# A change to a kernel

A Trainium2 kernel in raw Bass. Each change is traced through the code before it is run; then its result is given, and at the end why.

## The inputs

From the reference program:

~~~python
D_MODEL = 1024
BATCH = 1
SEQ = 256
DEPTH = 1
GRID_W = 64
CTX_LEN = 256
EPS = 1e-6
GROUP_DIM = 64
CONV_GROUPS = 4
CONV_W = CONV_GROUPS * GROUP_DIM
CONV_K = 3
SGU_GROUPS = 4
SGU_W = SGU_GROUPS * GROUP_DIM
CHUNK = 128
NA_HEADS = 8
NA_HEAD_DIM = GROUP_DIM
NA_W = NA_HEADS * NA_HEAD_DIM
NA_KH = 8
NA_KW = 16
MIX_W = CONV_W + SGU_W + NA_W
IN_W = 3 * CONV_W + 2 * SGU_W + 3 * NA_W
PEER_HEADS = 8
PEER_NKEYS = 128
PEER_N = PEER_NKEYS * PEER_NKEYS
PEER_DKEY = 256
PEER_TOPK = 16
TOKEN_BLOCK = 128
kernel_name = "hybrid_conv_sgu_natten_peer_dit"
_drawn_inputs = setup_inputs
def setup_inputs(seed: int = 0) -> dict:
    key = jax.random.key(seed)
    ks = jax.random.split(key, 21)
    D = D_MODEL
    def nrm(k, shape, s):
        return jax.random.normal(k, shape, jnp.float32) * s
    return {
        "x": nrm(ks[0], (BATCH, SEQ, D), 1.0),
        "c": nrm(ks[1], (BATCH, D), 1.0),
        "ctx": nrm(ks[2], (BATCH, CTX_LEN, D), 1.0),
        "c_ctx": nrm(ks[3], (D,), 1.0),
        "ada_w": nrm(ks[4], (DEPTH, D, 6 * D), 0.5 * D ** -0.5),
        "ada_b": nrm(ks[5], (DEPTH, 6 * D), 0.02),
        "norm1_g": 1.0 + nrm(ks[6], (DEPTH, D), 0.05),
        "w_in": nrm(ks[7], (DEPTH, D, IN_W), D ** -0.5),
        "conv_w": nrm(ks[8], (DEPTH, CONV_K, CONV_W), CONV_K ** -0.5),
        "sgu_w": nrm(ks[9], (DEPTH, SGU_GROUPS, CHUNK, CHUNK), CHUNK ** -0.5),
        "sgu_b": 1.0 + nrm(ks[10], (DEPTH, SGU_GROUPS, CHUNK), 0.1),
        "sgu_norm_g": 1.0 + nrm(ks[11], (DEPTH, SGU_W), 0.05),
        "na_rpb": nrm(ks[12], (DEPTH, NA_HEADS, 2 * NA_KH - 1, 2 * NA_KW - 1), 0.2),
        "out_norm_g": 1.0 + nrm(ks[13], (DEPTH, MIX_W), 0.05),
        "w_out": nrm(ks[14], (DEPTH, MIX_W, D), MIX_W ** -0.5),
        "norm2_g": 1.0 + nrm(ks[15], (DEPTH, D), 0.05),
        "peer_wq": nrm(ks[16], (DEPTH, D, PEER_HEADS * PEER_DKEY), D ** -0.5),
        "peer_subkeys": nrm(ks[17], (DEPTH, PEER_HEADS, 2, PEER_NKEYS, PEER_DKEY // 2), (PEER_DKEY // 2) ** -0.5),
        "peer_u": nrm(ks[18], (DEPTH, PEER_N, D), D ** -0.5),
        "peer_v": nrm(ks[19], (DEPTH, PEER_N, D), 0.5),
        "final_norm_g": 1.0 + nrm(ks[20], (D,), 0.05),
    }
def setup_inputs(seed=0):
    import zlib
    import numpy as np
    out = dict(_drawn_inputs(seed))
    spreads = {}
    factors = {'sgu_b': 4.66, 'sgu_norm_g': 6.662, 'na_rpb': 4.662, 'out_norm_g': 2.932, 'norm2_g': 2.743}
    for name, (base, spread) in spreads.items():
        noise = np.random.default_rng([zlib.crc32(name.encode()), seed]).standard_normal(out[name].shape)
        drawn = base * np.exp(spread * noise) if base else spread * noise
        out[name] = __import__('jax').numpy.asarray(drawn.astype(out[name].dtype))
    for name, factor in factors.items():
        out[name] = (out[name] * factor).astype(out[name].dtype)
    return out
~~~

## The kernel

This version passes the check below. Parts that the changes do not touch are left out, as marked.

~~~python
from contextlib import ExitStack
import concourse.bass as bass
from concourse import mybir
F32 = mybir.dt.float32
F32R = mybir.dt.float32r
U32 = mybir.dt.uint32
ALU = mybir.AluOpType
ACT = mybir.ActivationFunctionType
AX = mybir.AxisListType
P = 128
D = 1024
KD = D // P
T = 256
TB = T // P
CTX = 256
KEYS = T + CTX
HEADS, HD = 8, 64
CONV_T = 2
SGU_G = 4
EPS = 1e-6
PH = 8
NK = 128
TOPK = 16
LISTS = 2 * PH
BLK = 256
RING = 4
SIDE = 2
AHEAD = 4
NEG = -1.0e30
LOWEST = -3.0e38
SLOTS = 8
BANKS = 4
CHUNKS = NK
GT = 4
SUB = 32
SUBS = 3
ND = T - SUB * SUBS
ND1 = ND - P
ROWS = PH // 4 * TOPK
DOTS = SUBS * ROWS
GROUPS = ND // GT
MERGE = CHUNKS - GROUPS
A_AT = 8192
SCRATCH = (24576 - A_AT) // ND
EXP_AT = 56
TURN_AT = 72
EARLY = 32
GATHER = 4
WIDE_GATHER = 8
LATE = GROUPS - 1
OUT_BANKS = ((4, 3), (5, 3), (6, 2))
assert A_AT + CHUNKS * ND <= 28672 and EXP_AT < TURN_AT < MERGE
COL_C = 0
COL_ADA_B = COL_C + 2 * KD
COL_N1 = COL_ADA_B + 6 * KD
COL_N2 = COL_N1 + KD
COL_OG = COL_N2 + KD
COL_CONV = COL_OG + KD
COLS = COL_CONV + 3 * CONV_T
SH1, SC1, G1, SH2, SC2, G2 = range(6)
W_IN_BLOCKS = 11
OWN = (("w_in", 4), ("w_in", 3))
def schedule():
    steps = [("x_squares", 0)]
    behind = []
    splits = []
    def ada(b):
        steps.append(("ada", b))
        behind.append(b)
    def turn():
        if behind:
            b = behind.pop(0)
            steps.append(("spread" if b // 4 == G2 else "column", b))
    for i in range(4):
        ada(4 * SC1 + i)
        if i == 0:
            steps.append(("stat1", 0))
        ada(4 * SH1 + i)
        turn()
        turn()
        if i == 0:
            steps += [("split", n) for n in range(len(OWN))]
        steps.append(("scaled_h", i))
        if i:
            steps.append(("in_part", i - 1))
    steps += [("split", len(OWN)), ("in_part", 3)]
    later = [4 * s + b for s in (G1, SH2, SC2) for b in range(4)]
    for b in (4, 3, 1, 2, 0, 5, 6, 7, 8, 9, 10):
        steps.append(("w_in", b))
        splits.append(("w_in", b))
        if b == 3:
            steps.append(("ctx_squares", 0))
        if b == 2:
            steps.append(("stat1", 1))
        if b == 0:
            steps.append(("context", 0))
        if b == 4:
            steps.append(("split", len(OWN) + 1))
        elif b != 3 and len(splits) + 1 < W_IN_BLOCKS:
            steps.append(("split", len(splits) + 1))
        turn()
        turn()
        if b == 0:
            steps.append(("gating", 0))
        if b == 9:
            steps += [("squares", 0), ("squares", 1)]
        if b in (5, 6, 7):
            ada(later.pop(0))
        if b not in (3, 4, 10):
            ada(later.pop(0))
        if b == 9:
            steps += [("group", 0), ("group", 1)] + [("quarter", q) for q in range(4)]
    turn()
    ada(later.pop(0))
    splits += [("w_out", b) for b in range(4)]
    pairs = HEADS * TB // 2
    for j in range(pairs + 2):
        if j < pairs:
            steps += [("score_pair", j), ("scores", 2 * j), ("scores", 2 * j + 1)]
        if j == 0:
            turn()
        if j == pairs:
            steps.append(("out_part", 0))
        if 0 <= j - 2:
            steps.append(("attend_pair", j - 2))
        if 0 <= j - 1 < pairs:
            steps.append(("turned_pair", j - 1))
        if j == pairs:
            steps += [("group", 2), ("out_part", 1)]
        if 1 <= j <= 6:
            steps += [("quarter", 2 * j + 2), ("quarter", 2 * j + 3)]
        if 2 <= j <= 5:
            steps.append(("yn_round", j - 2))
        if 4 <= j <= 7:
            steps.append(("yn_rest", j - 4))
        if j == 6:
            steps.append(("squares", 2))
    q0 = len(splits)
    steps += [("squares", 3), ("out_part", 2), ("yn", 2), ("group", 3), ("out_part", 3), ("yn", 3)]
    steps += [("split", q0), ("split", q0 + 1), ("split", q0 + 2), ("w_out", 0), ("stat2", 0), ("x1_turned", 0)]
    ada(4 * G2)
    ada(4 * G2 + 1)
    steps.append(("split", q0 + 3))
    splits += [("w_q", b) for b in range(PH)]
    for b in range(PH):
        steps.append(("w_q", b))
        turn()
        if b == 0:
            steps.append(("keys", 0))
        if b == 0:
            steps.append(("split", q0 + 4))
        elif b >= 3 and b < 6:
            steps.append(("split", q0 + b + 2))
        if b >= 2:
            steps.append(("keys", b - 1))
        if b == 3:
            steps += [("rows_turned", n) for n in range(4)]
        if b in (4, 5):
            ada(4 * G2 + b - 2)
    turn()
    steps += [("rows_turned", n) for n in range(4, 2 * SUBS)]
    steps.append(("keys", PH - 1))
    return steps, splits
def blocks_of(steps):
    out = []
    for kind, b in steps:
        if kind == "w_out":
            out += [("w_out", n) for n in range(4)]
        elif kind in ("ada", "w_in", "w_q"):
            out.append((kind, b))
    out = [b for b in out if b not in OWN]
    for n, b in enumerate(OWN):
        out.insert(2 + n, b)
    waiting = [("ada", 4 * G2), ("ada", 4 * G2 + 1)]
    out = [b for b in out if b not in waiting]
    out_first = out.index(("w_out", 0))
    early = out[:out_first]
    side = [("ada", 4 * s + b) for s in (G1, SH2, SC2) for b in range(4)][:10]
    asked = {}
    for n, b in enumerate(early):
        mine = [m for m in early[:n] if m not in OWN and (m in side) == (b in side)]
        depth = SIDE if b in side else RING
        asked[b] = max(early.index(mine[-depth]) if b not in OWN and len(mine) >= depth else -AHEAD, n - AHEAD)
    early = sorted(early, key=lambda b: asked[b])
    out = early + out[out_first:]
    at = out.index(("w_q", RING - 1)) + 1
    out[at:at] = waiting
    first = out.index(("w_q", 0))
    second = [b for b in out[first:] if b not in waiting]
    return out, [[b for b in out if b not in second and b not in OWN and b not in side], second, side]
def row_slot(n):
    return n % GATHER if n < EARLY else (n - EARLY) % WIDE_GATHER
def row_fill(n):
    return sum(row_slot(m) == row_slot(n) for m in range(n + 1))
def bank_uses(steps):
    place, used, turn = {}, [0] * 8, [0]
    def put(name, b):
        place[name] = (b, used[b])
        used[b] += 1
    def ring(name, banks=(0, 1, 2, 3)):
        put(name, banks[turn[0] % len(banks)])
        turn[0] += 1
    sections = {SC1: 4, SH1: 5, G1: 6, SH2: 7, SC2: 6}
    for kind, n in steps:
        if kind == "stat1":
            put((kind, n), 7)
        elif kind == "w_in" and n >= 7:
            ring((kind, n, 0))
            ring((kind, n, 1))
        elif kind == "in_part":
            if n == 0:
                for m, (matrix, b) in enumerate(OWN):
                    put((matrix, b, 0), 6 + m)
        elif (kind, n) in OWN:
            pass
        elif kind == "w_in":
            ring((kind, n, 0))
        elif kind == "column" and n // 4 in (SC1, SH1):
            put(("mod_part", n), sections[n // 4])
        elif kind == "column":
            if n % 4 == 0:
                put(("mod", n // 4), sections[n // 4])
        elif kind == "score_pair":
            for e in range(2):
                put(("scores", 2 * n + e), (4, 2)[n % 2] + e)
        elif kind == "turned_pair":
            for e in range(2):
                put(("turned", 2 * n + e), 6 + e)
        elif kind == "attend_pair":
            if n % 2 == 0:
                put(("attend", n // 2), n // 2 % 2)
        elif kind == "group":
            put((kind, n), (2, 3, 0, 3)[n])
        elif kind == "out_part":
            if n in (0, 2):
                for m in (n, n + 1):
                    put(("w_out", m), 4 + m)
        elif kind == "w_out":
            pass
        elif kind == "stat2":
            put((kind, 0), 0)
        elif kind == "x1_turned":
            for j in range(4):
                put((kind, j), (1, 2, 3, 7)[j])
        elif kind in ("squares", "split", "context", "ctx_squares", "yn", "yn_round", "yn_rest", "quarter", "scores", "scaled_h", "x_squares"):
            pass
        elif kind == "keys":
            put((kind, n), 4 + n % 4)
        elif kind == "ada" and n in (4 * G2, 4 * G2 + 1):
            put((kind, n), 4 + n % 2)
        else:
            if (kind, n) == ("w_q", 0):
                turn[0] = 0
            ring((kind, n))
    return place, used
def build(nc, x_t, ctx_t, cols, rows, sgu_gain, final_gain, constants, sgu_wt, bias_mask, ada_w, w_in,
          w_out, w_q, subkeys_t, peer_u_t, peer_u, peer_v, out):
    steps, splits = schedule()
    blocks, rings = blocks_of(steps)
    place, used = bank_uses(steps)
    ring_of = {block: n for ring in rings for n, block in enumerate(ring)}
    sources = {"ada": ada_w, "w_in": w_in, "w_out": w_out, "w_q": w_q}
    v_rows = peer_v.rearrange("(a b) d -> a b d", b=NK)
    q0 = splits.index(("w_q", 0))
    def whole(n):
        return sum(kind != "w_out" for kind, _ in splits[:n + 1])
    def last_read(block_name):
        kind, b = block_name
        if kind == "w_in":
            return ("w_in", b, 1 if b >= 7 else 0)
        return ("w_out", 3) if kind == "w_out" else block_name
    with ExitStack() as stack:
        def sbuf(name, shape, dtype=F32):
            return stack.enter_context(nc.sbuf_tensor(name, shape, dtype))
        def sem(name):
            return stack.enter_context(nc.semaphore(name))
        bank = [stack.enter_context(nc.psum_tensor(f"bank{b}", [P, 512], F32)) for b in range(8)]
        with ExitStack() as views:
            def view(name, size, dtype=F32R):
                return views.enter_context(nc.sbuf_tensor(name, [P, size], dtype))
# ... lines 281 to 284 left out
            view("below_ring2", 1024)
            ring2_low = view("ring2_low", RING * KD * BLK)
            ring_low = view("ring_low", RING * KD * BLK)
        with ExitStack() as views:
            view("below_own", 8192)
            own_low = view("own_low", len(OWN) * KD * BLK)
        with ExitStack() as views:
            view("below_yn", 2048)
            yn_low = view("yn_low", KD * T)
            out_hi2 = view("out_hi2", KD * BLK)
        A = sbuf("A", [P, 32768])
        A3 = A[:, A_AT:A_AT + CHUNKS * ND].rearrange("p (c t) -> p c t", t=ND)
        at = [0]
        def part(size, start=None):
            if start is not None:
                at[0] = start
            at[0] += size
            return A[:, at[0] - size:at[0]]
        X1 = part(KD * T).rearrange("p (k t) -> p k t", k=KD)
        H = part(KD * KEYS).rearrange("p (k t) -> p k t", k=KD)
        H_lo = h_low[:, :].rearrange("p (k t) -> p k t", k=KD)
        C0 = part(KD * CTX).rearrange("p (k t) -> p k t", k=KD)
        YR = part(KD * T).rearrange("p (k t) -> p k t", k=KD)
        YS = part(KD * T).rearrange("p (k t) -> p k t", k=KD)
        cv_at = at[0]
        CV = part(6 * T).rearrange("p (k t) -> p k t", k=6)
        Z = part(CONV_T * (T + 2)).rearrange("p (k t) -> p k t", k=CONV_T)
        SU = part(2 * T).rearrange("p (k t) -> p k t", k=2)
        SV = part(TB * BLK).rearrange("p (b c) -> p b c", b=TB)
        Q = part(4 * T).rearrange("p (k t) -> p k t", k=4)
        K = part(4 * KEYS).rearrange("p (k t) -> p k t", k=4)
        V = part(4 * 512).rearrange("p (c n) -> p c n", c=4)
        PR = part(3 * KEYS).rearrange("p (b n) -> p b n", b=3)
        PT = part(3 * KEYS).rearrange("p (b c n) -> p b c n", b=3, c=4)
# ... lines 319 to 322 left out
        SVS = PT[:, 0, :, :].rearrange("p c n -> p (c n)").rearrange("p (b c) -> p b c", b=TB)
        sgb_row = PR[0:1, 0:2, :]
        g2_row = A[0:1, 12288:12288 + D]
        WR = part(RING * KD * BLK, 24576).rearrange("p (s k n) -> p s k n", s=RING, k=KD)
        own = A[:, 8192:8192 + len(OWN) * KD * BLK].rearrange("p (s k n) -> p s k n", s=len(OWN), k=KD)
        own_lo = own_low[:, :].rearrange("p (s k n) -> p s k n", s=len(OWN), k=KD)
        WR_lo = ring_low[:, :].rearrange("p (s k n) -> p s k n", s=RING, k=KD)
        WR2_lo = ring2_low[:, :].rearrange("p (s k n) -> p s k n", s=RING, k=KD)
        WR2 = A[:, 16384:24576].rearrange("p (s k n) -> p s k n", s=RING, k=KD)
        SQ = part(KD * KEYS, 15364).rearrange("p (k t) -> p k t", k=KD)
        YN = A[:, 2048:4096].rearrange("p (k t) -> p k t", k=KD)
        H2 = A[:, 4096:6144].rearrange("p (k t) -> p k t", k=KD)
        SK = A[:, 6144:8192].rearrange("p (l n) -> p l n", l=LISTS)
        QP = A[:, 8192:12288].rearrange("p (l t) -> p l t", l=LISTS)
        S = A[:, 28672:32768].rearrange("p (b l n) -> p b l n", b=TB, l=LISTS)
        BIG = A[:, 24576:26624]
# ... lines 339 to 352 left out
        BM = bias[:, :, :].rearrange("p s d -> p (s d)").rearrange("p (h b n) -> p h b n", h=HEADS, b=TB)
# ... lines 354 to 366 left out
        OT = A[:, A_AT:A_AT + KD * ND].rearrange("p (m t) -> p m t", t=ND)
# ... lines 368 to 375 left out
        weight_hi += [place_hi[n] for n in (0, 2, 3, 1, 0, 1, 0, 1)]
        hi_free = [None, None, None, splits[0]] + splits[2:W_IN_BLOCKS] + [("w_in", 10), ("w_in", 10)]
        hi_free += [None, ("scores", HEADS * TB - 1), ("scores", HEADS * TB - 1), ("w_out", 3)]
        hi_free += [("w_q", 0), ("w_q", 3), ("w_q", 4), ("w_q", 5)]
        h_hi = (h2_hi, h2_lo)
# ... lines 381 to 416 left out
        consts_in, x_in, ctx_in, cols_in, gating_in, bias_in, subkeys_in, g2_row_in = map(
            sem, ("consts_in", "x_in", "ctx_in", "cols_in", "gating_in", "bias_in", "subkeys_in", "g2_row_in"))
        own_full = [sem(f"own_full{n}") for n in range(len(OWN))]
        ring_full = [[sem(f"ring{r}_full{s}") for s in range((RING, RING, SIDE)[r])] for r in range(3)]
        bank_full = [sem(f"bank_full{b}") for b in range(8)]
        bank_free = [sem(f"bank_free{b}") for b in range(8)]
# ... lines 423 to 455 left out
        def opened(eng, name):
            b, use = place[name]
            if use:
                eng.wait_ge(bank_free[b], use)
            return bank[b]
        def full(eng, name):
            b, use = place[name]
            eng.wait_ge(bank_full[b], use + 1)
            return bank[b]
        def fill_sem(name):
            return bank_full[place[name][0]]
        def free_sem(name):
            return bank_free[place[name][0]]
        def which(block_name):
            return [block_name in ring for ring in rings].index(True)
        def raw(block_name):
            if block_name in OWN:
                return own[:, OWN.index(block_name)]
            r = which(block_name)
            return (WR, WR2, side_raw)[r][:, ring_of[block_name] % (RING, RING, SIDE)[r]]
        def low(block_name):
            if block_name in OWN:
                return own_lo[:, OWN.index(block_name)]
            return (WR_lo, WR2_lo)[which(block_name)][:, ring_of[block_name] % RING]
        def landed(eng, block_name):
            if block_name in OWN:
                eng.wait_ge(own_full[OWN.index(block_name)], 16)
            else:
                n, r = ring_of[block_name], which(block_name)
                depth = (RING, RING, SIDE)[r]
                eng.wait_ge(ring_full[r][n % depth], 16 * (n // depth + 1))
        @block.sync
        def _(sp):
            sp.dma_start(colv[:, :], cols).then_inc(cols_in, 16)
            sp.dma_start(X1, x_t).then_inc(x_in, 16)
            sp.dma_start(con[:, :], constants).then_inc(consts_in, 16)
            for n, (matrix, b) in enumerate(blocks):
                if (matrix, b) in OWN:
                    sp.dma_start(raw((matrix, b)), sources[matrix][b]).then_inc(own_full[OWN.index((matrix, b))], 16)
                else:
                    slot, r = ring_of[(matrix, b)], which((matrix, b))
                    depth = (RING, RING, SIDE)[r]
                    if slot >= depth:
                        old = place[last_read(rings[r][slot - depth])]
                        sp.wait_ge(bank_full[old[0]], old[1] + 1)
                    elif r == 1:
                        old = place[("attend", 3)]
                        sp.wait_ge(bank_full[old[0]], old[1] + 1)
                    sp.dma_start(raw((matrix, b)), sources[matrix][b]).then_inc(ring_full[r][slot % depth], 16)
                if n == 2 * RING + 2:
                    sp.dma_start(C0, ctx_t).then_inc(ctx_in, 16)
                if n == 2 * RING + 4:
                    sp.dma_start(sgb_row, rows[:, 0:2 * KEYS].rearrange("a (e n) -> a e n", e=2)).then_inc(gating_in, 16)
                    sp.dma_start(sg_gain, sgu_gain).then_inc(gating_in, 16)
                    sp.dma_start(swt, sgu_wt).then_inc(gating_in, 16)
                if (matrix, b) == ("w_q", PH - 1):
                    old, use = place[("w_q", 2)]
                    sp.wait_ge(bank_full[old], use + 1)
                    for j in range(4):
                        sp.dma_start(stage[j], peer_u_t[j]).then_inc(stage_full[j], 16)
                    old, use = place[("w_out", 3)]
                    sp.wait_ge(bank_full[old], use + 1)
                    for j in range(4, SLOTS):
                        sp.dma_start(stage[j], peer_u_t[j]).then_inc(stage_full[j], 16)
                if (matrix, b) == ("w_in", 10):
                    for last in rings[2][-SIDE:]:
                        old = place[last]
                        sp.wait_ge(bank_full[old[0]], old[1] + 1)
                    sp.dma_start(BM, bias_mask).then_inc(bias_in, 16)
                    sp.wait_ge(ctx_ready, KD)
                    sp.dma_start(SK, subkeys_t).then_inc(subkeys_in, 16)
                if (matrix, b) == ("w_q", 0):
                    sp.wait_ge(yr_ready, 1)
                    sp.dma_start(g2_row, rows[:, 2 * KEYS:]).then_inc(g2_row_in, 16)
            with sp.Fori(1, CHUNKS // SLOTS) as i:
                for j in range(SLOTS):
                    sp.wait_ge(u_read, i * SLOTS + (j + 1 - SLOTS))
                    sp.dma_start(stage[j], peer_u_t[i * SLOTS + j]).then_inc(stage_full[j], 16)
            for j in range(SLOTS):
                sp.wait_ge(u_read, CHUNKS + j + 1 - SLOTS)
                sp.dma_start(stage[j], v_rows[j]).then_inc(stage_full[j], 16)
            with sp.Fori(1, CHUNKS // SLOTS) as i:
                for j in range(0, SLOTS, 2):
                    sp.wait_ge(v_read, i * SLOTS + (j + 1 - SLOTS))
                    sp.dma_start(stage[j], v_rows[i * SLOTS + j]).then_inc(stage_full[j], 16)
            sp.wait_ge(gates_done, GROUPS)
            sp.dma_start(fin, final_gain).then_inc(fin_in, 16)
            for n in range(2 * TB):
                tb, half = n // 2, slice(n % 2 * 512, n % 2 * 512 + 512)
                sp.wait_ge(out_ready, n + 1)
                sp.dma_start(out[tb * P:(tb + 1) * P, half], x1n[:, tb, half]).then_inc(stored, 16)
            sp.wait_ge(stored, 16 * 2 * TB)
        @block.tensor
        def _(pe):
            def weights(block_name):
                landed(pe, block_name)
                return raw(block_name)
            def split_weights(block_name):
                n = splits.index(block_name)
                if n < q0 + 3:
                    pe.wait_ge(weight_split, whole(n))
                else:
                    pe.wait_ge(query_split, n - q0 - 2)
                return weight_hi[n], low(block_name)
            def contract3(o, lhs, rhs, ready=None):
                for k in range(KD):
                    if ready is not None:
                        pe.wait_ge(ready, k + 1)
                    (a_hi, a_lo), (b_hi, b_lo) = lhs(k), rhs(k)
                    pe.matmul(o, a_hi, b_hi, start=(k == 0), stop=False)
                    pe.matmul(o, a_hi, b_lo, start=False, stop=False)
                    mm = pe.matmul(o, a_lo, b_hi, start=False, stop=(k == KD - 1))
                return mm
            def contract(o, lhs, rhs, ready=None):
                for k in range(KD):
                    if ready is not None:
                        pe.wait_ge(ready, k + 1)
                    mm = pe.matmul(o, lhs(k), rhs(k), start=(k == 0), stop=(k == KD - 1))
                return mm
            def ada(b):
                o = opened(pe, ("ada", b))
                w = weights(("ada", b))
                for k in range(KD):
                    q = slice(32 * (k % 4), 32 * (k % 4) + 32)
                    mm = pe.matmul(o[q, 0:BLK], csil[:, k, :], w[:, k, :], start=(k < 4), stop=(k >= 4),
                                   tile_position=(0, 32 * (k % 4)))
                mm.then_inc(fill_sem(("ada", b)), 1)
            ada_blocks = [b for kind, b in steps if kind == "ada"]
            def column(b):
                s, n = b // 4, ada_blocks.index(b)
                early = s in (SC1, SH1)
                if early:
                    o = opened(pe, ("mod_part", b))
                else:
                    o = opened(pe, ("mod", s)) if b % 4 == 0 else bank[place[("mod", s)][0]]
                pe.wait_ge(mrow_ready, n + 1)
                for m in range(2):
                    c = 2 * (2 * (b % 4) + m)
                    mm = pe.matmul(o[:, c:c + 2], mrow[:, n % 2, m * P:(m + 1) * P], row_pick, start=True, stop=True)
                if early:
                    mm.then_inc(fill_sem(("mod_part", b)), 1)
                elif b % 4 == 3:
                    mm.then_inc(fill_sem(("mod", s)), 1)
            def spread(b):
                n, c = ada_blocks.index(b), b % 4 * BLK
                o = opened(pe, ("spread", b))
                pe.wait_ge(mrow_ready, n + 1)
                pe.wait_ge(g2_row_in, 16)
                pe.matmul(o[:, 0:BLK], row_ones, mrow[:, n % 2, :], start=True, stop=False)
                pe.matmul(o[:, 0:BLK], ones[0:1, :], g2_row[:, c:c + BLK], start=False, stop=True)\
                  .then_inc(fill_sem(("spread", b)), 1)
            def in_projection(b):
                w_hi, w_lo = split_weights(("w_in", b))
                def w(m):
                    return lambda k: (w_hi[:, k, m * P:(m + 1) * P], w_lo[:, k, m * P:(m + 1) * P])
                def all_w(k):
                    return w_hi[:, k, :], w_lo[:, k, :]
                def h(t, size=P):
                    return lambda k: (h_hi[t // T][:, k, t % T:t % T + size], H_lo[:, k, t:t + size])
                if b in (0, 1, 2, 5, 6):
                    o = opened(pe, ("w_in", b, 0))
                    for m in range(2):
                        mm = contract3(o[:, m * T:(m + 1) * T], w(m), h(0, T))
                    mm.then_inc(fill_sem(("w_in", b, 0)), 1)
                elif b in (7, 8):
                    pe.wait_ge(ctx_ready, KD)
                    for m in range(2):
                        o = opened(pe, ("w_in", b, m))
                        for t in (0, T):
                            mm = contract3(o[:, t:t + T], w(m), h(t, T))
                        mm.then_inc(fill_sem(("w_in", b, m)), 1)
                else:
                    for m in range(2):
                        o = opened(pe, ("w_in", b, m))
                        for c in range(2):
                            mm = contract3(o[:, c * BLK:(c + 1) * BLK], h((2 * m + c) * P), all_w)
                        mm.then_inc(fill_sem(("w_in", b, m)), 1)
            def in_part(i):
                (tokens_hi, tokens_lo), (dims_hi, dims_lo) = (split_weights(b) for b in OWN)
                o = [opened(pe, b + (0,)) if i == 0 else bank[place[b + (0,)][0]] for b in OWN]
                for k in (2 * i, 2 * i + 1):
                    pe.wait_ge(h_ready, k + 1)
                    for t in range(2):
# ... lines 639 to 641 left out
                        for n, (lhs, rhs) in enumerate(products):
                            mm = pe.matmul(o[0][:, t * BLK:(t + 1) * BLK], lhs, rhs, start=(k == 0 and t == 0 and n == 0),
                                           stop=(k == KD - 1 and n == 2), skip_group_check=True)
                    if k == KD - 1:
                        mm.then_inc(fill_sem(OWN[0] + (0,)), 1)
                    for m in range(2):
                        cc = slice(m * P, (m + 1) * P)
                        products = [(dims_hi[:, k, cc], h_hi[0][:, k, :]), (dims_hi[:, k, cc], H_lo[:, k, 0:T]),
                                    (dims_lo[:, k, cc], h_hi[0][:, k, :])]
                        for n, (lhs, rhs) in enumerate(products):
                            mm = pe.matmul(o[1][:, m * T:(m + 1) * T], lhs, rhs, start=(k == 0 and m == 0 and n == 0),
                                           stop=(k == KD - 1 and n == 2), skip_group_check=True)
                    if k == KD - 1:
                        mm.then_inc(fill_sem(OWN[1] + (0,)), 1)
            def gating():
                o = opened(pe, ("gating", 0))
# ... lines 658 to 683 left out
            def turned_pair(j):
                for v in (2 * j, 2 * j + 1):
                    o = opened(pe, ("turned", v))
                    pe.wait_ge(prob_ready, v + 1)
                    for c in range(4):
                        mm = pe.transpose(o[:, c * P:(c + 1) * P], probs[v % 4][:, c * P:(c + 1) * P], ident)
                    mm.then_inc(fill_sem(("turned", v)), 1)
            def attend_pair(j):
                hp, tb = j // 2, j % 2
                name = ("attend", hp)
                o = opened(pe, name) if tb == 0 else bank[place[name][0]]
                pe.wait_ge(pt_ready, 2 * j + 2)
                for c in range(4):
                    for e in range(2):
                        mm = pe.matmul(o[HD * e:HD * e + HD, tb * P:(tb + 1) * P],
                                       V[:, c, (2 * hp + e) * HD:(2 * hp + e + 1) * HD], PT[:, (2 * j + e) % 3, c, :],
                                       start=(c == 0), stop=(c == 3))
                if tb == 1:
                    mm.then_inc(fill_sem(name), 1)
            def group_sums(j):
                o = opened(pe, ("group", j))
                pe.wait_ge(ys_ready, j + 1)
                pe.matmul(o[:, :], group_ones, YS[:, 2 * j:2 * j + 2, :], start=True, stop=True)\
                  .then_inc(fill_sem(("group", j)), 1)
            def out_products(k, dims):
                w = [(weight_hi[splits.index(("w_out", b))], low(("w_out", b))) for b in range(4)]
                pe.wait_ge(yn_split, k + 1)
                for m in dims:
                    name = ("w_out", m // 2)
                    o = opened(pe, name) if k == 0 and m % 2 == 0 else bank[place[name][0]]
                    oo, cc = o[:, m % 2 * T:m % 2 * T + T], slice(m % 2 * P, m % 2 * P + P)
                    a_hi, a_lo = w[m // 2]
                    pe.matmul(oo, a_hi[:, k, cc], yn_hi[:, k, :], start=(k == 0 and m % 2 == 0), stop=False,
                              skip_group_check=True)
                    pe.matmul(oo, a_hi[:, k, cc], YN_lo[:, k, :], start=False, stop=False, skip_group_check=True)
                    mm = pe.matmul(oo, a_lo[:, k, cc], yn_hi[:, k, :], start=False, stop=(k == KD - 1),
                                   skip_group_check=True)
                    if k == KD - 1 and m % 2 == 1:
                        mm.then_inc(fill_sem(("w_out", m // 2)), 1)
            def out_part(i):
                pe.wait_ge(first_quarter_split, 4)
                pe.wait_ge(quarter_split, 12 if i >= 2 else 4)
                for k in (2 * (i % 2), 2 * (i % 2) + 1):
                    out_products(k, range(4, KD) if i >= 2 else range(4))
            def out_projection():
                for k in range(4, KD):
                    out_products(k, range(KD))
            def second_stat():
                o = opened(pe, ("stat2", 0))
                for m in range(KD):
                    if m % 2 == 0:
                        pe.wait_ge(x1s_ready, m // 2 + 1)
                    mm = pe.matmul(o[:, 0:T], ones, YS[:, m, :], start=(m == 0), stop=(m == KD - 1))
                mm.then_inc(fill_sem(("stat2", 0)), 1)
            def turned_x1():
                for j in range(4):
                    o = opened(pe, ("x1_turned", j))
                    for m in range(4):
                        mm = pe.transpose(o[:, m * P:(m + 1) * P],
                                          X1[:, 4 * (j % 2) + m, (j // 2) * P:(j // 2 + 1) * P], ident)
                    mm.then_inc(fill_sem(("x1_turned", j)), 1)
            def turned_rows(n):
                o = opened(pe, ("rows_turned", n))
                s = n // 2
                tokens = slice(ND + s * SUB, ND + (s + 1) * SUB)
                for m in range(4):
                    k = 4 * (n % 2) + m
                    for q in range(4):
                        mm = pe.matmul(o[q * SUB:(q + 1) * SUB, m * P:(m + 1) * P], H2[:, k, tokens], ident,
                                       start=True, stop=True, tile_position=(0, q * SUB))
                mm.then_inc(fill_sem(("rows_turned", n)), 1)
            def queries(b):
                w_hi, w_lo = split_weights(("w_q", b))
                o = opened(pe, ("w_q", b))
                for m in range(2):
                    mm = contract3(o[:, m * T:(m + 1) * T],
                                   lambda k: (w_hi[:, k, m * P:(m + 1) * P], w_lo[:, k, m * P:(m + 1) * P]),
                                   lambda k: (h2_hi[:, k, :], h2_lo[:, k, :]), h2_split if b == 0 and m == 0 else None)
                mm.then_inc(fill_sem(("w_q", b)), 1)
            def keys(h):
                if h == 0:
                    pe.wait_ge(subkeys_in, 16)
                o = opened(pe, ("keys", h))
                pe.wait_ge(qp_ready, h + 1)
                for tb in range(TB):
                    for l in range(2):
                        m = 2 * tb + l
                        mm = pe.matmul(o[:, m * P:(m + 1) * P], QP[:, 2 * h + l, tb * P:(tb + 1) * P],
                                       SK[:, 2 * h + l, :], start=True, stop=True)
                mm.then_inc(fill_sem(("keys", h)), 1)
            for kind, n in steps:
# ... lines 775 to 788 left out
                elif kind == "in_part":
                    in_part(n)
                elif (kind, n) in OWN:
                    pass
                elif kind == "w_in":
                    in_projection(n)
                elif kind == "gating":
# ... lines 796 to 807 left out
                elif kind == "out_part":
                    out_part(n)
                elif kind == "w_out":
                    out_projection()
                elif kind == "stat2":
# ... lines 813 to 821 left out
            def u_chunk(j, fill):
                o = bank[j % BANKS][:, 0:ND]
                pe.wait_ge(stage_full[j], fill)
                for k in range(KD):
                    mm = pe.matmul(o, stage[j][:, k * P:(k + 1) * P], H2[:, k, 0:ND],
                                   start=(k == 0), stop=(k == KD - 1))
                mm.then_inc(u_read, 1)
            def gates(j, g):
                pe.wait_ge(one1_made, g + 1)
                pe.wait_ge(one2_made, g + 1)
                for t in range(GT):
                    mm = pe.matmul(bank[4 + j][:, t * NK:(t + 1) * NK], ONE1[:, j, t, :], ONE2[:, j, t, :],
                                   start=True, stop=True)
                mm.then_inc(gates_done, 1)
# ... lines 836 to 869 left out
            def v_chunk(c):
                pe.wait_ge(stage_full[c % SLOTS], 16 * (CHUNKS // SLOTS + c // SLOTS + 1))
                m = 0
                for b, count in OUT_BANKS:
                    for n in range(count):
                        mm = pe.matmul(bank[b][:, n * ND:(n + 1) * ND], stage[c % SLOTS][:, m * P:(m + 1) * P],
                                       A3[:, c, :], start=(c == 0 and n == 0), stop=(c == CHUNKS - 1),
                                       skip_group_check=True)
                        m += 1
# ... lines 879 to 884 left out
            for c in range(CHUNKS):
                if c >= MERGE and (c - MERGE) % 8 == 0:
                    pe.wait_ge(multiplied, c - MERGE + 8)
                v_chunk(c)
# ... lines 889 to 911 left out
        def probs_out(act, v):
            name = ("turned", v)
            o = full(act, name)
            act.activation(PT[:, v % 3, :, :].rearrange("p c n -> p (c n)"), o[:, :], ACT.Copy)\
               .then_inc(pt_ready, 1)
            act.wait_ge(pt_ready, v + 1)
            act.sem_inc(free_sem(name), 1)
        def group_root(act, m):
            name = ("group", m)
            o = full(act, name)
            if m >= 2:
                act.wait_ge(yn_ready, 2 * m - 2)
            act.activation(roots[m % 2], o[:, :], ACT.Sqrt, bias=eps[:, :], scale=1.0 / HD).then_inc(yroot_ready, 1)
        @block.scalar
        def _(act):
# ... lines 927 to 931 left out
            def round_h(part, of=range(KD)):
                for k in of:
                    act.wait_ge(h_full, KD * part + k + 1)
                    act.activation(h_hi[part][:, k, :], H[:, k, part * T:(part + 1) * T], ACT.Copy)\
                       .then_inc(h_rounded, 1)
            def projection(b):
                for half in range(2 if b >= 7 else 1):
                    name = ("w_in", b, half)
                    o = full(act, name)
                    two = o[:, :].rearrange("p (m t) -> p m t", m=2)
# ... lines 942 to 962 left out
            def round_h2(k):
                act.wait_ge(h2_ready, k + 1)
                act.activation(h2_hi[:, k, :], H2[:, k, :], ACT.Copy).then_inc(h2_hi_ready, 1)
            ada_seen = 0
            for kind, n in steps:
# ... lines 968 to 979 left out
                elif kind == "quarter":
                    name, kk = ("w_out", n // 4), slice(n % 4 * 2, n % 4 * 2 + 2)
                    if n % 4 == 0:
                        free = hi_free[splits.index(name)]
                        if free:
                            full(act, last_read(free))
                        landed(act, name)
                    act.activation(weight_hi[splits.index(name)][:, kk, :], raw(name)[:, kk, :],
                                   ACT.Copy).then_inc(quarter_rounded, 1)
                elif kind == "yn_round" or kind == "yn":
                    for k in (n,) if kind == "yn_round" else (2 * n, 2 * n + 1):
                        act.wait_ge(yn_ready, k + 1)
# ... lines 992 to 1067 left out
            def gelu_chunk(j, c):
                act.wait_ge(u_read, c + 1)
                act.activation(A3[:, c, :], bank[j % BANKS][:, 0:ND], ACT.Gelu_apprx_tanh).then_inc(a_made, 1)
            def gelu_beside(j, n, reused=True):
                if reused:
                    act.wait_ge(multiplied, n - 1)
                act.wait_ge(u_read, n + (MERGE + 1))
                act.activation(gelu_buf[:, j % 2, :], bank[j % BANKS][:, 0:ND], ACT.Gelu_apprx_tanh)\
                   .then_inc(a_made, 1)
            def one2_squares(j, g, reused=True):
                if reused:
                    act.wait_ge(gates_done, g - 1)
                for t in range(GT):
                    last = act.activation(ONE2[:, j % 2, t, :], iota, ACT.Square,
                                          bias=choice_t[:, 0, bass.ds(g * GT + t, 1)])
                last.then_inc(one2_square, 1)
            def one2_rest(j, g):
                act.wait_ge(one2_square, g + 1)
                for t in range(GT):
                    last = act.activation(ONE2[:, j % 2, t, :], ONE2[:, j % 2, t, :], ACT.Relu,
                                          bias=choice_t[:, 2, bass.ds(g * GT + t, 1)], scale=-2.0)
                last.then_inc(one2_made, 1)
# ... lines 1090 to 1112 left out
            def gate_steps(i, j):
                one2_squares(j, i * SLOTS + j)
                one2_rest(j, i * SLOTS + j)
                gelu_beside((j - 1) % SLOTS, i * SLOTS + (j - 1))
# ... lines 1117 to 1141 left out
        def quarter_rest(eng, n):
            name, kk = ("w_out", n // 4), slice(n % 4 * 2, n % 4 * 2 + 2)
            slot = ring_of[name] % RING
            eng.wait_ge(quarter_rounded, n + 1)
            eng.tensor_tensor(WR_lo[:, slot, kk, :], WR[:, slot, kk, :],
                              weight_hi[splits.index(name)][:, kk, :].bitcast(F32), ALU.subtract)\
               .then_inc(first_quarter_split if n < 4 else quarter_split, 1)
        @block.vector
        def _(dve):
            chain = [0]
            def link(ins):
                chain[0] += 1
                ins.then_inc(dve_done, 1)
                dve.wait_ge(dve_done, chain[0])
# ... lines 1156 to 1159 left out
            def modulation(s):
                o = full(dve, ("mod", s))
                b = colv[:, COL_ADA_B + s * KD:COL_ADA_B + (s + 1) * KD].unsqueeze(2).broadcast_to([P, KD, 2])
                link(dve.tensor_tensor(mod[:, s, :, :], o[:, 0:2 * KD].rearrange("p (k v) -> p k v", v=2), b, ALU.add))
                dve.sem_inc(free_sem(("mod", s)), 1)
            def modulation_part(b):
                s, kk = b // 4, slice(2 * (b % 4), 2 * (b % 4) + 2)
                c = 4 * (b % 4)
                o = full(dve, ("mod_part", b))
                bb = colv[:, COL_ADA_B + s * KD:COL_ADA_B + (s + 1) * KD][:, kk].unsqueeze(2).broadcast_to([P, 2, 2])
                link(dve.tensor_tensor(mod[:, s, kk, :], o[:, c:c + 4].rearrange("p (k v) -> p k v", v=2), bb, ALU.add))
                dve.sem_inc(free_sem(("mod_part", b)), 1)
                if s == SC1:
                    link(dve.scalar_tensor_tensor(gain1[:, kk, :], mod[:, SC1, kk, :], 1.0,
                                                  colv[:, COL_N1:COL_N1 + KD][:, kk].unsqueeze(2)
                                                  .broadcast_to([P, 2, 2]), ALU.add, ALU.mult))
            def scale_h(part, of=range(KD)):
                for k in of:
                    h = H[:, k, part * T:(part + 1) * T]
                    dve.tensor_scalar(h, h, gain1[:, k, part:part + 1], mod[:, SH1, k, part:part + 1], ALU.mult,
                                      ALU.add).then_inc(h_full, 1)
                    if k != of[0]:
                        rest_of_h(part, k - 1)
                rest_of_h(part, of[-1])
            def rest_of_h(part, k):
                tt = slice(part * T, (part + 1) * T)
                dve.wait_ge(h_rounded, KD * part + k + 1)
                dve.tensor_tensor(H_lo[:, k, tt], H[:, k, tt], h_hi[part][:, k, :].bitcast(F32), ALU.subtract)\
                   .then_inc((h_ready, ctx_ready)[part], 1)
            def group_reciprocal(j):
                dve.wait_ge(yroot_ready, j + 1)
                dve.sem_inc(free_sem(("group", j)), 1)
                link(dve.reciprocal(roots[j % 2], roots[j % 2]))
            def norm(k):
                j, m = k // 2, k % 2
                dve.scalar_tensor_tensor(YN[:, k, :], YR[:, k, :], colv[:, COL_OG + k:COL_OG + k + 1],
                                         roots[j % 2][:, m * T:(m + 1) * T], ALU.mult, ALU.mult)\
                   .then_inc(yn_ready, 1)
            def softmax(j):
                for u in (2 * j, 2 * j + 1):
                    o = full(dve, ("scores", u))
                    dve.tensor_reduce(nmax[:, u:u + 1], o[:, :], AX.X, ALU.max, negate=True).then_inc(nmax_ready, 1)
                for v in (2 * j, 2 * j + 1):
                    dve.wait_ge(exp_ready, v + 1)
                    dve.sem_inc(free_sem(("scores", v)), 1)
                    link(dve.reciprocal(pinv[:, v:v + 1], psum_[:, v:v + 1]))
                    dve.tensor_scalar(probs[v % 4], probs[v % 4], pinv[:, v:v + 1], None, ALU.mult)\
                       .then_inc(prob_ready, 1)
            def attended(j):
                o = full(dve, ("attend", j))
                link(dve.tensor_copy(YR[:, 4 + j, :], o[:, 0:T]))
                dve.sem_inc(free_sem(("attend", j)), 1)
                if j % 2:
                    dve.sem_inc(yr_ready, 1)
            def weight_rest(n):
                dve.wait_ge(weight_rounded, whole(n))
                dve.tensor_tensor(low(splits[n]), raw(splits[n]),
                                  weight_hi[n].bitcast(F32), ALU.subtract).then_inc(weight_split, 1)
# ... lines 1218 to 1220 left out
                def made(ins):
                    ins.then_inc(topk_step, 1)
                    steps_done[0] += 1
                def then(k):
                    beside(k)
                    dve.wait_ge(topk_step, steps_done[0])
# ... lines 1227 to 1268 left out
            def row_dots(n):
                s, c = n // ROWS, n % ROWS
                slot = row_slot(n)
                g = gathered[slot]
                dve.wait_ge(row_full[slot], 16 * row_fill(n))
                dve.tensor_tensor_reduce(g, g, h2_rows[:, s, :], 1.0, 0.0, ALU.mult, ALU.add, row_dot[:, s, c:c + 1])\
                   .then_inc(row_used, 1)
            def row_sums(n):
                s, c = (n - DOTS) // ROWS, (n - DOTS) % ROWS
                slot = row_slot(n)
                g, w = gathered[slot], row_gate[:, s, c:c + 1]
                dve.wait_ge(row_full[slot], 16 * row_fill(n))
                if c == 0:
                    dve.tensor_scalar(sums[s][:, :], g, w, None, ALU.mult).then_inc(row_used, 1)
                else:
                    dve.wait_ge(row_used, n)
                    dve.scalar_tensor_tensor(sums[s][:, :], g, w, sums[s][:, :], ALU.mult, ALU.add)\
                       .then_inc(row_used, 1)
            rows_done = [0]
            def row(count=1):
                for _ in range(count):
                    n = rows_done[0]
                    if n < DOTS:
                        row_dots(n)
                    elif n < 2 * DOTS:
                        row_sums(n)
                    rows_done[0] += 1
            def weigh_rows():
                dve.wait_ge(row_gelu, 1)
                dve.wait_ge(gate_in, 16 * 4 * SUBS)
                link(dve.tensor_tensor(row_gate[:, :, :], row_gate[:, :, :], row_dot[:, :, :], ALU.mult))
            for kind, n in steps:
# ... lines 1301 to 1384 left out
                elif kind == "stat2":
# ... lines 1386 to 1388 left out
                    LAG = 3
# ... lines 1390 to 1458 left out
            def one1(j, g):
                dve.tensor_tensor(ONE1[:, j % 2, :, :], iota.unsqueeze(1).broadcast_to([P, GT, NK]),
                                  choice_t[:, 1, g * GT:(g + 1) * GT].unsqueeze(2).broadcast_to([P, GT, NK]),
                                  ALU.is_equal).then_inc(one1_made, 1)
            def gate(j, g):
                dve.wait_ge(gates_done, g + 1)
                a = A3[:, :, bass.ds(g * GT, GT)]
                dve.tensor_tensor(a, a, bank[4 + j % 2][:, :].rearrange("p (t c) -> p c t", t=GT), ALU.mult)\
                   .then_inc(gated, 1)
            def multiply(j, n):
                dve.wait_ge(a_made, n + (MERGE + 1))
                dve.tensor_tensor(A3[:, n + MERGE, :], A3[:, n + MERGE, :], gelu_buf[:, j % 2, :], ALU.mult)\
                   .then_inc(multiplied, 1)
# ... lines 1472 to 1496 left out
            def residual(n):
                tb, half = n // 2, slice(n % 2 * 512, n % 2 * 512 + 512)
                tmp = A[:, 10240 + n * 512:10240 + n * 512 + 512]
                dve.wait_ge(folded, n + 1)
                link(dve.tensor_tensor(tmp, bank[n][:, :], g2b[:, half], ALU.mult))
                dve.tensor_tensor(x1n[:, tb, half], x1n[:, tb, half], tmp, ALU.add).then_inc(res_ready, 1)
            def final_sum(tb):
                dve.wait_ge(fsq_ready, 2 * tb + 2)
                dve.tensor_tensor(fsum[:, 1, tb:tb + 1], fsum[:, 0, 2 * tb:2 * tb + 1], fsum[:, 0, 2 * tb + 1:2 * tb + 2],
                                  ALU.add).then_inc(fsum_ready, 1)
            def final_norm(tb):
                dve.wait_ge(froot_ready, tb + 1)
                link(dve.reciprocal(fsum[:, 1, TB + tb:TB + tb + 1], fsum[:, 2, tb:tb + 1]))
                for half in (slice(0, 512), slice(512, D)):
                    dve.scalar_tensor_tensor(x1n[:, tb, half], x1n[:, tb, half], fsum[:, 1, TB + tb:TB + tb + 1],
                                             fin[:, half], ALU.mult, ALU.mult).then_inc(out_ready, 1)
# ... lines 1513 to 1537 left out
            def gather(n):
                s, c, slot = n % DOTS // ROWS, n % ROWS, row_slot(n)
                before = [m for m in range(n) if row_slot(m) == slot]
                if before:
                    pool.wait_ge(row_used, before[-1] + 1)
                pool.indirect_dma_start(gathered[slot], None, peer_u if n < DOTS else peer_v,
                                        bass.IndirectOffsetOnAxis(ap=row_expert[:, s, c:c + 1], axis=0))\
                    .then_inc(row_full[slot], 16)
# ... lines 1546 to 1568 left out
def bias_places():
    import numpy as np
    grid_w, kh, kw = 64, 8, 16
    q = np.arange(T)
    r, c = q // grid_w, q % grid_w
    start = np.clip(c - kw // 2, 0, grid_w - kw)
    inside = (c[None, :] >= start[:, None]) & (c[None, :] < start[:, None] + kw)
    dr = r[None, :] - r[:, None] + kh - 1
    dc = np.where(inside, c[None, :] - c[:, None] + kw - 1, 0)
    return inside, dr, dc
def kernel(**inputs):
# ... lines 1580 to 1584 left out
    def tiles(a):
        return np.ascontiguousarray(a.reshape(-1, P, a.shape[-1]).transpose(1, 0, 2))
    def column(a):
        return a.reshape(-1, P).T
    def in_blocks(a):
        return np.ascontiguousarray(a.reshape(KD, P, -1, BLK).transpose(2, 1, 0, 3))
# ... lines 1591 to 1597 left out
    constants = np.concatenate([np.eye(P), np.ones((P, P)), np.kron(np.eye(2), np.ones((HD, HD))),
                                np.tile(np.arange(P), (P, 1)), np.tile(pick[:, 0:1], (1, P)), pick[:, 0:2],
# ... lines 1600 to 1626 left out
    args = [nc.dram_tensor(k, v.shape, mybir.dt.from_np(v.dtype), kind="ExternalInput").ap()
            for k, v in arrays.items()]
    result = nc.dram_tensor("out_x", (T, D), F32, kind="ExternalOutput").ap()
# ... lines 1630 to 1633 left out
~~~

## The check

Each version is built for the chip and then run in the instruction-level simulator with its race detector on. The run must end, and the outputs must be finite and agree with the reference within bounds. A version can fail by a data race, a semaphore race, a deadlock, NaN or inf, wrong values, a read of memory that it has not written, or a refusal by the build. The simulator fills memory that was never written with NaN and refuses most reads of bytes that still belong to an earlier tile. The race detector takes semaphore waits and drains, with what follows from them, as order. Queue order serves between TensorE's matmuls and transposes, except in the row-tile case below; on another engine it does not order a compute instruction's write after an earlier compute instruction's read, whatever the distance. It also counts as data races, when nothing orders them, two engines on one PSUM bank and 32-partition quadrant, reads included; two matmuls from different row tiles of one tiling mode into one bank and quadrant; and two Pool instructions in which different Q7 cores both read or both write the same 16 partitions, the cores being counted from each operand's start partition. A wait on an engine's compute instruction covers its earlier compute instructions. Most reads of SBUF or PSUM bytes last written under another tensor's name are refused, padding included.

## Change 1, to the kernel above

~~~diff
--- before.py
+++ after.py
@@ -25,7 +25,6 @@
 BLK = 256
 RING = 4
 SIDE = 2
-AHEAD = 4
 NEG = -1.0e30
 LOWEST = -3.0e38
 SLOTS = 8
@@ -90,9 +89,9 @@
         splits.append(("w_in", b))
         if b == 3:
             steps.append(("ctx_squares", 0))
-        if b == 2:
+        if b == 0:
             steps.append(("stat1", 1))
-        if b == 0:
+        if b == 5:
             steps.append(("context", 0))
         if b == 4:
             steps.append(("split", len(OWN) + 1))
@@ -104,9 +103,9 @@
             steps.append(("gating", 0))
         if b == 9:
             steps += [("squares", 0), ("squares", 1)]
-        if b in (5, 6, 7):
+        if b in (7, 8):
             ada(later.pop(0))
-        if b not in (3, 4, 10):
+        if b not in (3, 4):
             ada(later.pop(0))
         if b == 9:
             steps += [("group", 0), ("group", 1)] + [("quarter", q) for q in range(4)]
@@ -176,11 +175,15 @@
     out_first = out.index(("w_out", 0))
     early = out[:out_first]
     side = [("ada", 4 * s + b) for s in (G1, SH2, SC2) for b in range(4)][:10]
+    first_side = early.index(side[0]) - RING + 0.5
     asked = {}
     for n, b in enumerate(early):
         mine = [m for m in early[:n] if m not in OWN and (m in side) == (b in side)]
         depth = SIDE if b in side else RING
-        asked[b] = max(early.index(mine[-depth]) if b not in OWN and len(mine) >= depth else -AHEAD, n - AHEAD)
+        if b in OWN or len(mine) < depth:
+            asked[b] = first_side if b in side else -1
+        else:
+            asked[b] = early.index(mine[-depth])
     early = sorted(early, key=lambda b: asked[b])
     out = early + out[out_first:]
     at = out.index(("w_q", RING - 1)) + 1
@@ -205,6 +208,8 @@
         if kind == "stat1":
             put((kind, n), 7)
         elif kind == "w_in" and n >= 7:
+            if n == 10:
+                turn[0] = 0
             ring((kind, n, 0))
             ring((kind, n, 1))
         elif kind == "in_part":
@@ -517,7 +522,7 @@
                     sp.wait_ge(bank_full[old], use + 1)
                     for j in range(4, SLOTS):
                         sp.dma_start(stage[j], peer_u_t[j]).then_inc(stage_full[j], 16)
-                if (matrix, b) == ("w_in", 10):
+                if (matrix, b) == ("w_out", 0):
                     for last in rings[2][-SIDE:]:
                         old = place[last]
                         sp.wait_ge(bank_full[old[0]], old[1] + 1)
~~~

### Trace

1. The diff in order.
   - `AHEAD` goes. The request order of `early` changes, and with it SP's DMA order.
   - `stat1 1` (bank 7, SQ) moves from b=2 to b=0. `context` (H, H_lo, `h_hi[1]`, `ctx_ready`) moves from b=0 to b=5.
   - The second ada slot moves from b in (5,6,7) to (7,8), and b=10 gains one. This touches ring banks 0-3, `mrow` and banks 6 and 7.
   - `asked` is recomputed with `first_side`. It feeds WR, `side_raw` and the `ring_full` semaphores.
   - `bank_uses` resets `turn[0]` at w_in 10.
   - BM and SK loads move from after block (w_in,10) to after block (w_out,0).

2. Do the pops of `later` balance? b=7,8 give 2, and b=1,2,0,5,6,7,8,9,10 give 9. With the `ada(later.pop(0))` after the loop that is 12, the length of `later`. Order: ada 8 at b=1, 9 at 2, 10 at 0, 11 at 5, 12 at 6, 13,14 at 7, 15,16 at 8, 17 at 9, 18 at 10, 19 after the loop. The list neither runs out nor leaves a block.

3. Is `mrow[:, n % 2]` reused before its column reads it? Columns: 8 at b=2, 9 at 0, 10 at 5, 11 at 6, 12 at 7, 13,14 at 8, 15,16 at 9, 17 at 10, 18 in the `turn()` before ada 19, and 19 in the j==0 turn. `behind` never holds more than two, and column n-2 always precedes ada n on PE. A consumer that waits for ada n's fill therefore also has column n-2 completed, since matmuls finish in program order (the Trainium skill, TensorE page). The copy into `mrow` is in left-out lines.

4. Section banks. Bank 7 serves stat1 0, w_in 3, stat1 1 (b=0), then mod SH2 from column 12 (b=7). Bank 6 serves w_in 4, mod G1 (columns 8-11, b=2..6), then mod SC2 from column 16 (b=9). `place` is made in the same step order as PE issues, and `opened` waits `bank_free[b] >= use`. No two uses overlap.

5. Ring banks by hand. The first eight ada take 0,1,2,3,0,1,2,3. Then w1:0, a8:1, w2:2, a9:3, w0:0, gating:1, a10:2, w5:3, a11:0, w6:1, a12:2, w7:3,0, a13:1, a14:2, w8:3,0, a15:1, a16:2, w9:3,0, a17:1, group 0:2, group 1:3. After the reset w10:0,1, a18:2, a19:3. Can the reset put a live use under another? w10 half 0 opens bank 0 after w9 half 1 is freed, and half 1 opens bank 1 after a17 is freed. Every fill still waits for the bank's whole free count, so the reset only renames places.

6. Does group 0 or 1 block PE? a18 needs group 0's bank 2 free, and a19 needs group 1's bank 3. `dve.sem_inc(free_sem(("group", j)), 1)` depends on `yroot_ready` from ACT. In the old walk, w_in 10 half 0 was already in bank 3 behind group 1, so that release already had to occur before w_in 10. The new demand comes no earlier. Group 1 itself needs w9 half 0 evacuated by ACT, whose projection precedes the group step. Closed.

7. Scores pair 0 takes banks 4,5 and pair 1 takes 2,3, after a18 and a19. Attend takes 0,1 after w10. `opened` counts all of these.

8. Sorted request order. The unsorted indices are a4 0, a0 1, O4 2, O3 3, a5 4, a1 5, a6 6, a2 7, a7 8, a3 9, w1 10, a8 11, w2 12, a9 13, w0 14, a10 15, w5 16, a11 17, w6 18, a12 19, w7 20, a13 21, a14 22, w8 23, a15 24, a16 25, w9 26, a17 27, w10 28, a18 29, a19 30. Then `first_side` = 11-4+0.5 = 7.5. Sorted with keys: a4,a0,O4,O3,a5,a1 (-1), a6 0, a2 1, a7 4, a3 5, w1 6, w2 7, a8 and a9 7.5, w0 8, w5 9, w6 10, a10 11, w7 12, a11 13, w8 14, a12 15, w9 16, a13 17, w10 18, a14 19, a18 20, a15 21, a16 22, a19 23, a17 24.

9. Can SP and PE wait on each other? Each key is the index of the read SP waits for, and the sort makes these waits non-decreasing. Each block's own index is above its key: a middle one, w7, waits for w2's read (12) and has index 20; the last, a17, waits for a15 (24) and is needed at 27. Every wait before a block in SP's queue is thus for an earlier PE read. No cycle.

10. Is the order inside each ring still the use order? Side is a8..a17. Ring 0 is eight ada, w1,w2,w0,w5,w6,w7,w8,w9,w10,a18,a19, then w_out. w10 is entry 16 (slot 0), a18 slot 1, a19 slot 2, and w_out 0 is entry 19 (slot 3). The count before w_out is still 19, so the w_out slots do not move. `landed` and `raw` both use `ring_of`, so the fill values follow.

11. Extra DMAs at fixed positions. n=10 is still w1, so C0 loads after the same wait (a6 read). n=12 was w2 and is now a8; w2 is now at 11, so its wait (a2 read) has been passed too. The gating loads keep their earlier ordering. a8 is issued after w2 rather than before it, which only adds order.

12. SQ lies at 15364..19460 over Q (15364..16388), K and part of V. Does stat1 1, now after w_in 0, still read its squares intact? Projections 1, 2 and 0 come from the conv part; their destinations are in left-out lines, though CV is 12288..13824. Q's first writer is w_in 5, whose evacuation waits for `full` of w_in 5, and PE issues that after stat1 1. That completion covers the stat matmuls, so Q cannot be overwritten early.

13. Context at b=5. `scale_h(1)` increments `h_full`, ACT's `round_h(1)` waits `KD * part + k + 1`, and `rest_of_h` increments `ctx_ready`. Both engines take this after their w_in 5 work and before b=7. PE waits `pe.wait_ge(ctx_ready, KD)` at b=7. W_in 5 and 6 use `h(0, T)` only, never context tokens. Gating now stands between stat1 1 and context; whether it shares a temporary with the statistics is in left-out lines and is not guessed.

14. Splits. At b=2 split 5 (w_in 5) is made and at b=0 split 6, so w_in 5 does not wait for anything behind context. Split 7 at b=5 waits for `hi_free[7]` = w_in 5, already issued. Closed.

15. BM and SK. Block (w_out,0) waits for w9's read; then SP waits for a16 and a17 fills (indices 25, 27), loads BM, waits `ctx_ready`, and loads SK. Does a reader of BM precede these on PE? Scores start after a19, whose raw block is already requested. `side_raw`'s last reads are covered by `rings[2][-SIDE:]`. SK is 6144..8192, C0's bytes, and `ctx_ready` still guards them; the keys step waits `subkeys_in`. Quarters 0-3 at b=9 need only w_out 0, requested before the BM waits. Those waits hold no one up.

16. Weighing: the printed lines give balanced lists, counted bank uses, an acyclic DMA order and guarded overlays. The riskiest new access is stat1 1's later read of SQ beside Q, closed by `full` on w_in 5 after PE's program order. The residual doubt is the unseen statistics temporaries across gating. The forecast is that the version passes.

Verdict before the run: it passes the check (chance of passing: 82 in 100).

### Result

The version passed the check.

## Why change 1 passed

A near version deadlocked:

~~~text
DeadlockException: Deadlock detected!
simulate(): machine quiescent with 52 timeline(s) still parked — deadlock:
  core 0 I-102: parked on SemWait { wait: SyncWait { sync_type: semaphore, id: 122, ant_name: Some("bank_full2"), wait_mode: sem_ge_imm, wait_value: Some(7), wait_reg: None }, receive_overhead_ns: 0 }
  core 0 I-4447: parked on SemWait { wait: SyncWait { sync_type: semaphore, id: 122, ant_name: Some("bank_full2"), wait_mode: sem_ge_imm, wait_value: Some(6), wait_reg: None }, receive_overhead_ns: 8 }
[cut]
~~~

From that version to this one:

~~~diff
--- before.py
+++ after.py
@@ -523,5 +523,5 @@
                     for j in range(4, SLOTS):
                         sp.dma_start(stage[j], peer_u_t[j]).then_inc(stage_full[j], 16)
-                if (matrix, b) == ("w_in", 10):
+                if (matrix, b) == ("w_out", 0):
                     for last in rings[2][-SIDE:]:
                         old = place[last]
~~~

The easiest break was where SP stops for the `BM` load. The new sort gives SP's queue as "w_in 10, a14, a18, a15, a16, a19, a17", then w_out 0. The `BM` load first waits for the last two side blocks, `for last in rings[2][-SIDE:]`, that is ada 16 and 17.

The near version made that wait right after w_in 10. SP would then have to request ada 14 to 17 later in the same queue, so ada 16 could never be filled.

Its message fits. Bank 2 is filled by ada 5, ada 7, w_in 2, ada 10, ada 12, ada 14 and ada 16, so `bank_full2` 7 is ada 16's fill. I-102 is likely SP waiting there. I-4447, parked at 6, is likely a consumer of ada 14, the first block SP never requested.

With `if (matrix, b) == ("w_out", 0):` every block of `early` is requested first, since `out = early + out[out_first:]`. The fills of ada 16 and 17 then depend on nothing behind the wait. w_out 0 is also already requested, which quarters 0 to 3 need on ACT before w_in 10. The rule comes from the code: SP's waits stand in its own queue. In the kernel before the change, the old sort with `AHEAD` set the request order.

On a chip. No chip run of this version is shown, and a pass in the simulator leaves that open.

The trace in hindsight. The forecast was right. Step 15 decided it: w_out 0 waits for w_in 9's read, and only then does SP wait for ada 16 and 17, whose blocks are requested before it; step 8's order and step 9's check of the ring waits support that. The trace did not say that the old place, after w_in 10, would deadlock with this sort, though its own list shows it. The recount agrees on the sort keys, the ring banks, the 19 ring entries before w_out and the SQ range. Steps 3, 12 and 13 leaned on left-out lines for the `mrow` copy, the projection targets and the statistics temporaries; the pass settles these doubts for the simulator.

To carry over. When a change reorders the DMA requests of one queue, recheck each extra wait tied to a fixed block in that queue: every load that its awaited fill depends on must be requested before it.
